# Hybrid gated delta-rule and softmax attention block with gated output projection

A Trainium2 kernel in raw Bass, and a series of changes to it. Each change is traced through the code, then its result is given.

SP streams weight tiles from HBM into the four slots of `raw`; ScalarE rounds each tile but the first, which VectorE rounds, into `w_hi`, VectorE puts the remainder of each tile but the first, whose remainder GpSimd computes, into `w_lo`, and TensorE multiplies both parts into PSUM banks. ScalarE and VectorE each run the step loop `for S in range(3 * OUT0)`, 288 steps, in which the decay gates, key and value fronts, triangular solves and per-head stages are placed at fixed steps. GpSimd computes small norm terms and moves blocks through DRAM. In the tail four 512-column results stand in `bank[2]` to `bank[5]`; ScalarE squares them for the norm, VectorE multiplies them by `post`, scales them and adds the input `x`, and SP stores `res`. Each engine has its own instruction stream, and explicit semaphores alone order the engines.

## The inputs

The reference program's inputs, by name, type and shape:

~~~text
x: float32 [1, 256, 1024]
norm_pre_w: float32 [1024]
w_in: float32 [1024, 10256]
b_gate: float32 [2048]
conv_w: float32 [4, 3072]
dn_a_log: float32 [8]
dn_dt_bias: float32 [8]
dn_onorm_w: float32 [128]
rel_bias: float32 [32, 8]
w_branch: float32 [2, 1024, 1024]
w_out: float32 [1024, 1024]
norm_post_w: float32 [1024]
~~~

## The kernel

This version passes the check below. Parts that the changes do not touch are left out, as marked.

~~~python
from contextlib import ExitStack
import numpy as np
import concourse.bass as bass
from concourse import mybir
F32 = mybir.dt.float32
F32R = mybir.dt.float32r
ALU = mybir.AluOpType
ACT = mybir.ActivationFunctionType
AX_X = mybir.AxisListType.X
P = 128
HALF = P // 2
D = 1024
SEQ = 256
NC = SEQ // P
KT = D // P
HEADS = 8
EPS = 1e-6
NEG_INF = -1e30
BUCKETS, MAX_DIST = 32, 2048
SCALE = float(P) ** -0.5
CONV = 4
BLK = 32
NBLK = P // BLK
SLOTS = 4
LEAD = 2
WARM = 7
FIRST = "KVKKVKKVKKVKVVVV"
K_TILES = [n for n, kind in enumerate(FIRST) if kind == "K"]
V_TILES = [n for n, kind in enumerate(FIRST) if kind == "V"]
EARLY = 12
GATES_A = len(FIRST)
HEAD0 = GATES_A + EARLY
PER_HEAD = 6
GATES_B = HEAD0 + HEADS * PER_HEAD
BRANCH0 = GATES_B + 2 * KT - EARLY
OUT0 = BRANCH0 + 2 * KT
TILES = OUT0 + KT
A0, A_STRIDE = 3 * HEAD0, 3 * PER_HEAD
U0, W0, UW_STRIDE = 99, 114, 18
TOKENS = {10: 0, 16: 1, 19: 2, 24: 3, 27: 4, 32: 5, 35: 6, 41: 7}
SIM = {28: 0, 29: 1, 30: 2, 31: 3, 36: 4, 37: 5, 42: 6, 43: 7}
E0 = 26
GATE_ROWS = [(60, 61), (72, 73), (88, 91), (3 * BRANCH0, 3 * BRANCH0 + 1)]
GATE_TANH = [62, 74, 94, 3 * BRANCH0 + 3]
M_TURN = 3 * BRANCH0 + 40
PAIRS = BLK // 2
STEPS = 18
SUB_AT = [56, 57, 57, 59, 60, 62, 63, 65, 66, 68, 71, 71, 72, 74, 75, 77, 79, 80]
COL_Q, COL_K, COL_V, COL_ZA = 0, D, 2 * D, 3 * D
COL_BD = 4 * D
COL_B = COL_BD + 2 * HEADS
HEAD_COLS = [COL_Q, COL_V, COL_B + D, COL_B, COL_ZA, COL_B + 3 * D]
COL_VB = COL_B + 2 * D
COL_GATE = COL_B + 4 * D
R_PRE, R_ON, ROWS = CONV * 24, CONV * 24 + 8, CONV * 24 + 9
C_ID, C_ONE, C_TRI, C_ALL = (P * i for i in range(4))
BIAS_W = 384
# ... lines 58 to 73 left out
def build(nc, x, norm_pre_w, w_in, b_gate, conv_w, dn_a_log, dn_dt_bias, dn_onorm_w, rel_bias, w_branch, w_out,
          norm_post_w, consts, onehot, out):
    with ExitStack() as ctx:
        def sb(name, shape, dt=F32):
            return ctx.enter_context(nc.sbuf_tensor(name, shape, dt))
        def sem(name):
            return ctx.enter_context(nc.semaphore(name))
        banks = ctx.enter_context(nc.psum_tensor("banks", [P, 8 * 512], F32))
# ... lines 82 to 143 left out
        def two(start):
            return sub[:, start:start + 256].rearrange("p (c n) -> p c n", c=NC)
# ... lines 146 to 164 left out
        bias_rows = nc.dram_tensor("bias_rows", [HEADS, BIAS_W], F32, kind="Internal").ap()
        g_rows = nc.dram_tensor("g_rows", [HEADS, SEQ], F32, kind="Internal").ap()
        m_blocks = nc.dram_tensor("m_blocks", [HEADS * NC, NBLK, BLK, BLK], F32, kind="Internal").ap()
        t_blocks = nc.dram_tensor("t_blocks", [HEADS * NC, NBLK, BLK, BLK], F32, kind="Internal").ap()
# ... lines 169 to 246 left out
        s_m_lo = sem("s_m_lo")
        s_mdiag = sem("s_mdiag")
        s_lac = sem("s_lac")
        s_mx = sem("s_mx")
        s_nk = sem("s_nk")
        s_nmx = sem("s_nmx")
        s_o0_p = sem("s_o0_p")
        s_o1_p = sem("s_o1_p")
        s_o_f = sem("s_o_f")
        s_o_p = sem("s_o_p")
        s_o_r = sem("s_o_r")
        s_o_sq = sem("s_o_sq")
        s_o_t = sem("s_o_t")
        s_o_w = sem("s_o_w")
        s_on = sem("s_on")
        s_oo = sem("s_oo")
        s_ot_p = sem("s_ot_p")
        s_out = sem("s_out")
        s_pexp = sem("s_pexp")
# ... lines 266 to 328 left out
        def _(sp):
            for c in range(NC):
                sp.dma_start(xin[:, c, :], x[0, c * P:(c + 1) * P, :]).then_inc(s_x_in[c], 16)
            sp.dma_start(cst[:, 0:P], consts[:, 0:P]).then_inc(s_ident, 16)
            sp.dma_start(rows[0:R_PRE, :], conv_w.rearrange("k (t p) -> (k t) p", p=P)).then_inc(s_rows, 16)
            sp.dma_start(rows[R_PRE:R_ON, :], norm_pre_w.rearrange("(t p) -> t p", p=P)).then_inc(s_rows, 16)
            sp.dma_start(rows[R_ON:ROWS, :], dn_onorm_w.rearrange("(t p) -> t p", p=P)).then_inc(s_rows, 16)
            def load(n, t, src):
                if t % 2 == 0 and not (isinstance(n, int) and n < SLOTS):
                    sp.wait_ge(s_lo, n)
                slot = t % SLOTS
                sp.dma_start(raw[:, slot, :].rearrange("p (k n) -> p k n", k=src.shape[1]), src).then_inc(s_raw[slot], 16)
            def w_tile(col):
                return w_in[:, col:col + P].rearrange("(k p) n -> p k n", p=P)
# ... lines 343 to 354 left out
            first_load(0)
            sp.dma_start(hot, onehot).then_inc(s_hot, 16)
            sp.dma_start(relb[0:BUCKETS, :], rel_bias).then_inc(s_hot, 16)
            first_load(1)
            sp.dma_start(cst[:, P:], consts[:, P:]).then_inc(s_cst, 16)
            sp.dma_start(wbd[:], w_in[:, COL_BD:COL_B].rearrange("(k p) n -> p k n", p=P)).then_inc(s_bd_w, 16)
            sp.dma_start(alog[:], dn_a_log.rearrange("(a n) -> a n", a=1).to_broadcast([P, HEADS])).then_inc(s_small, 16)
            sp.dma_start(dtb[:], dn_dt_bias.rearrange("(a n) -> a n", a=1).to_broadcast([P, HEADS])).then_inc(s_small, 16)
            for n in range(2, len(FIRST)):
                first_load(n)
                if n == 12:
                    sp.wait_ge(s_bd_p, 1)
                    for group in range(3):
                        part = b_gate[512 * group:512 * group + 512].rearrange("(a n) -> a n", a=1)
                        sp.dma_start(early_rows[group], part.to_broadcast([P, 512])).then_inc(s_rows_e, 16)
            for g in range(EARLY):
                gate_load(GATES_A + g, g // 4, g % 4)
# ... lines 372 to 377 left out
            for t in range(2 * KT):
                half, branch, q = t // 4 % 2, 1 - t // 8, t % 4
                group_load(BRANCH0 + t, w_branch[branch][256 * q:256 * q + 256, 512 * half:512 * half + 512])
            sp.wait_ge(s_pv_p, HEADS)
            sp.dma_start(post, norm_post_w.rearrange("(a n) -> a n", a=1).to_broadcast([P, D])).then_inc(s_post, 16)
            for k in range(KT):
                load(OUT0 + k, OUT0 + k, w_out[k * P:(k + 1) * P, :].rearrange("p (k n) -> p k n", k=1))
            for c in range(NC):
                load(TILES + c, TILES + c, x[0, c * P:(c + 1) * P, :].rearrange("p (k n) -> p k n", k=1))
            for c in range(NC):
                for e in range(2):
                    cols = slice(512 * e, 512 * e + 512)
                    sp.wait_ge(s_o_f, 2 * c + e + 1)
                    sp.dma_start(out[0, c * P:(c + 1) * P, cols], res[:, c, cols]).then_inc(s_out, 16)
            sp.wait_ge(s_out, 32 * NC)
        @block.gpsimd
        def _(pool):
            pool.memset(relb[BUCKETS:BUCKETS + 1, :], NEG_INF).then_inc(s_relb, 1)
            pool.wait_ge(s_relb, 1)
            pool.memset(tiny[:, 8:12], -0.5).then_inc(s_pre_r, 1)
            pool.wait_ge(s_pre_r, 1)
            pool.memset(power[:, 0], 0.5).then_inc(s_power, 1)
            pool.memset(power[:, 1], -1.0).then_inc(s_power, 1)
            pool.wait_ge(s_power, 2)
            pool.wait_ge(s_pre_sq[0], 1)
            pool.tensor_scalar(tiny[:, 0:1], tiny[:, 0:1], 1.0, EPS, ALU.mult, ALU.add).then_inc(s_pre_r, 1)
            pool.wait_ge(s_pre_sq[1], 2)
            pool.tensor_tensor(tiny[:, 1:2], tiny[:, 1:2], tiny[:, 4:5], ALU.add).then_inc(s_pre_r, 1)
            pool.wait_ge(s_pre_r, 3)
            pool.tensor_tensor(tiny[:, 2:4], tiny[:, 0:2], tiny[:, 8:10], ALU.pow).then_inc(s_pre_r, 1)
            pool.wait_ge(s_pre_r, 4)
            pool.wait_ge(s_hi, 1)
# ... lines 410 to 442 left out
            def store_blocks():
                pool.wait_ge(s_la, 8)
                for b in range(NBLK):
                    part = slice(BLK * b, BLK * b + BLK)
                    pool.dma_start(m_blocks[0:8, b].rearrange("a r n -> r a n"),
                                   la_all[part, 0:4, :, part].rearrange("p h c n -> p (h c) n")
                                   ).then_inc(s_M_out, 16)
# ... lines 450 to 515 left out
            def o_norm(g):
                pool.wait_ge(s_so, 2 * g + 2)
                pool.tensor_tensor(so[:, 2:4], so[:, 0:2], rnq[:, g % 2, :], ALU.add).then_inc(s_f, 1)
                pool.wait_ge(s_f, 2 * g + 1)
                pool.tensor_tensor(so[:, 6:8], so[:, 2:4], tiny[:, 8:10], ALU.pow).then_inc(s_f, 1)
                pool.wait_ge(s_f, 2 * g + 2)
            def compact(g):
# ... lines 523 to 532 left out
            for g in range(HEADS):
# ... lines 534 to 539 left out
                    q_norm(g + 1)
                if g + 2 < HEADS:
                    compact(g + 2)
            pool.memset(tiny[:, 14:15], 4 * EPS).then_inc(s_pre_c, 1)
            pool.wait_ge(s_pre_c, 1)
            for c in range(NC):
                pool.wait_ge(s_o_sq, 2 * c + 1)
                pool.tensor_tensor(tiny[:, 28 + c:29 + c], tiny[:, 24 + 2 * c:25 + 2 * c], tiny[:, 14:15],
                                   ALU.add).then_inc(s_o_t, 1)
                pool.wait_ge(s_o_t, 2 * c + 1)
                pool.wait_ge(s_o_sq, 2 * c + 2)
                pool.tensor_tensor(tiny[:, 28 + c:29 + c], tiny[:, 28 + c:29 + c],
                                   tiny[:, 25 + 2 * c:26 + 2 * c], ALU.add).then_inc(s_o_t, 1)
                pool.wait_ge(s_o_t, 2 * c + 2)
                pool.tensor_tensor(tiny[:, 30 + c:31 + c], tiny[:, 28 + c:29 + c], tiny[:, 8:9],
                                   ALU.pow).then_inc(s_o_r, 1)
                pool.wait_ge(s_o_r, c + 1)
        @block.scalar
        def _(sa):
            ac = nc.scalar.activation
            def split_hi(n, t, turn):
                sa.wait_ge(s_raw[t % SLOTS], 16 * turn)
                if not (isinstance(n, int) and n < SLOTS):
                    sa.wait_ge(s_tile, n - SLOTS + 1)
                nc.scalar.copy(w_hi[:, t % SLOTS, :], raw[:, t % SLOTS, :]).then_inc(s_hi, 1)
            sa.wait_ge(s_x_in[0], 16)
            ac(flat_bias[:, 0:D], xin[:, 0, :], ACT.Square, scale=D ** -0.5, accum_out=tiny[:, 0:1]).then_inc(s_pre_sq[0], 1)
            sa.wait_ge(s_x_in[1], 16)
            ac(flat_bias[:, D:D + D // 2], xin[:, 1, 0:D // 2], ACT.Square, scale=D ** -0.5,
               accum_out=tiny[:, 1:2]).then_inc(s_pre_sq[1], 1)
            sa.wait_ge(s_pre_r, 4)
            ac(xn[:, 0, 0:D // 2], xin[:, 0, 0:D // 2], ACT.Copy, scale=tiny[:, 2:3]).then_inc(s_pre_x[0], 1)
            ac(xn[:, 1, D // 2:], xin[:, 1, D // 2:], ACT.Copy, scale=tiny[:, 3:4]).then_inc(s_pre_x[1], 1)
            sa.wait_ge(s_vec, 1)
            for k in range(KT):
                sa.wait_ge(s_hT, k + 1)
                ac(h_hi[:, k, :], x_T[k], ACT.Copy, scale=vec[:, R_PRE + k:R_PRE + k + 1]).then_inc(s_h_hi, 1)
            sa.wait_ge(s_hi, 1)
            split_hi(1, 1, 1)
            sa.wait_ge(s_bd_w, 16)
            nc.scalar.copy(wbd2[:, :, 0:2 * HEADS], wbd[:]).then_inc(s_bd_hi, 1)
            def gates(S):
                if S == 7:
                    sa.wait_ge(s_bd, 1)
                    ac(gt[:, 0], bd[:, :, 0:HEADS], ACT.Tanh, scale=0.5).then_inc(s_ga, 1)
                    sa.wait_ge(s_gv, 2)
                    ac(gt[:, 2], gt[:, 1], ACT.Abs).then_inc(s_ga, 1)
                    sa.wait_ge(s_ga, 2)
                    ac(gt[:, 3], gt[:, 2], ACT.Exp, scale=-1.0).then_inc(s_ga, 1)
                    sa.wait_ge(s_small, 32)
                    ac(tiny[:, 16:24], alog[:], ACT.Exp).then_inc(s_ga, 1)
                    sa.wait_ge(s_gs, 1)
                    ac(gt[:, 5], gt[:, 4], ACT.Ln).then_inc(s_ga, 1)
                elif S == 13:
                    sa.wait_ge(s_gc, 3)
                    ac(tab[:, 7, :], tab[:, 5, :], ACT.Exp).then_inc(s_tab, 1)
                    ac(tab[:, 8, :], gt[:, 9, 0], ACT.Exp).then_inc(s_tab, 1)
            def decay(i):
                h, c = i // NC, i % NC
                sa.wait_ge(s_Em, h // 4 + 1)
                ac(E_all[:, h, c, :], E_all[:, h, c, :], ACT.Exp, bias=ng[:, c, h:h + 1]).then_inc(s_E, 1)
            def key_front(j, s):
                a = j % 2
                if s == 0:
                    sa.wait_ge(s_tile, K_TILES[j] + 1)
                    if j >= 2:
                        sa.wait_ge(s_kact, j - 1)
                    ac(acc[:, a, :], bank[a][:, 0:SEQ], ACT.Copy, scale=tap(CONV - 1, 1, j)).then_inc(s_tap0, 1)
                elif s == 2:
                    sa.wait_ge(s_tap, 3 * j + 3)
                    ac(tacc[:, a, :], acc[:, a, :], ACT.Tanh, scale=0.5).then_inc(s_tanh, 1)
            def key_tokens(j):
                sa.wait_ge(s_kt_p, j + 1)
                ps = bD[:, 0:256]
                for c in range(NC):
                    if j or c:
                        sa.wait_ge(s_ksq, 2 * j + c)
                    ac(junk[:, 0:P], ps[:, P * c:P * c + P], ACT.Square,
                       accum_out=ssqk[:, c, j:j + 1]).then_inc(s_ksq, 1)
                nc.scalar.copy(k0_all[:, j, :], ps[:, 0:P]).then_inc(s_k0, 1)
            def value_front(i):
                group, c = i // NC, i % NC
                if c == 0:
                    sa.wait_ge(s_vg_p, group + 1)
                else:
                    sa.wait_ge(s_tile, V_TILES[4 * group + 3] + 1)
                nc.scalar.copy(vtok_all[:, c, 512 * group:512 * group + 512],
                               ((bE, bF), (bB, bE))[group][c]).then_inc(s_vtok, 1)
            def store_blocks():
                sa.wait_ge(s_la, 16)
                for b in range(NBLK):
                    part = slice(BLK * b, BLK * b + BLK)
                    sa.dma_start(m_blocks[8:16, b].rearrange("a r n -> r a n"),
                                   la_all[part, 4:8, :, part].rearrange("p h c n -> p (h c) n")
                                   ).then_inc(s_M_out2, 16)
            def load_blocks():
                sa.wait_ge(s_M_out2, 16 * NBLK)
# ... lines 637 to 640 left out
            def gate_tanh(group):
                sa.wait_ge(s_gate_b, 2 * group + 2)
                ac(th[group], th[group], ACT.Tanh, scale=0.5).then_inc(s_gate_th, 1)
            def m_parts(half, b):
                sa.wait_ge(s_m_turned, half + 1)
                k = 4 * half + 2 * b
                nc.scalar.copy(m_hi[:, k:k + 2, :], m_banks[half][b].rearrange("p (k n) -> p k n", k=2)).then_inc(s_m_hi, 1)
            def front(h, s):
                n = HEAD0 + PER_HEAD * h + s // 3 - 1
                t, ps = s // 3 - 1, bank[n % 2][:, 0:SEQ]
                if s == 8:
                    sa.wait_ge(s_tap, 24 + 6 * h + 6)
                    ac(tacc[:], acc[:], ACT.Tanh, scale=0.5).then_inc(s_tanh, 1)
                if s % 3:
                    return
                sa.wait_ge(s_tile, n + 1)
                if t < 2:
                    if t == 0:
                        sa.wait_ge(s_kact, HEADS)
                        if h:
                            sa.wait_ge(s_act, h)
                    ac(acc[:, t, :], ps, ACT.Copy, scale=tap(CONV - 1, 2 * t, h)).then_inc(s_tap0, 1)
                elif t < 4:
                    if t == 2 and h:
                        sa.wait_ge(s_sc_p, h)
                    nc.scalar.copy(bT[:, t - 2, :], ps).then_inc(s_bT, 1)
                else:
                    if h:
                        sa.wait_ge(s_gz, 2 * (h - 1) + t - 3)
                    ac(tz[:, t - 4, :], ps, ACT.Tanh, scale=0.5).then_inc(s_tz, 1)
            def stage_a(g, s):
                vb = vb2[:, g % 2]
                if s == 13:
# ... lines 674 to 677 left out
                    for c in range(NC):
                        ac(vb[:, c, :], bA[:, P * c:P * c + P], ACT.Copy, scale=tab[:, 2 + c, g:g + 1]).then_inc(s_vb, 1)
                    sa.wait_ge(s_q_p, g + 1)
                    if g:
# ... lines 682 to 692 left out
                elif s == 19:
                    sa.wait_ge(s_rsum, g + 1)
                    ac(sc[:, 0:256], sc[:, 0:256], ACT.Copy, scale=mx[:, 6:7]).then_inc(s_pn, 1)
                    ac(sc[:, 256:384], sc[:, 256:384], ACT.Copy, scale=mx[:, 7:8]).then_inc(s_pn, 1)
                elif s == 22:
                    sa.wait_ge(s_pt_p, g + 1)
                    nc.scalar.copy(pt[:], bB[:, 0:BIAS_W]).then_inc(s_pt, 1)
                elif s == 26:
                    sa.wait_ge(s_yb32, g + 1)
                    nc.scalar.copy(y_hi[:, 1, g:g + 1, :], one(y32[:, 1, :])).then_inc(s_yhi_b, 1)
            def stage_w(g, s):
                if s == 1:
                    sa.wait_ge(s_v0_p, g + 1)
                    ac(v0d, bE[:, 0:P], ACT.Copy, scale=tab[:, 6, g:g + 1]).then_inc(s_v0, 1)
                    ac(v0, bE[:, 0:P], ACT.Copy, scale=tab[:, 0, g:g + 1]).then_inc(s_v0, 1)
                elif s == 4:
                    sa.wait_ge(s_s1_p, g + 1)
                    nc.scalar.copy(s1, bE[:, 0:P]).then_inc(s_s1, 1)
                elif s == 5:
                    sa.wait_ge(s_oo, 2 * g + 1)
                    if g:
                        sa.wait_ge(s_so, 2 * g)
                    ac(junk[:, 256:384], oo[:, 0, :], ACT.Square, scale=P ** -0.5, accum_out=so[:, 0:1]).then_inc(s_so, 1)
                elif s == 7:
                    sa.wait_ge(s_qs_p, g + 1)
                    ac(qs, bF[:, P:2 * P], ACT.Copy, scale=tab[:, 7, g:g + 1]).then_inc(s_qs, 1)
                elif s == 10:
                    sa.wait_ge(s_v1_p, g + 1)
                    ac(v1, bE[:, 0:P], ACT.Copy, scale=tab[:, 1, g:g + 1]).then_inc(s_v1, 1)
                elif s == 14:
                    sa.wait_ge(s_oo, 2 * g + 2)
                    sa.wait_ge(s_so, 2 * g + 1)
                    ac(junk[:, 256:384], oo[:, 1, :], ACT.Square, scale=P ** -0.5,
                       accum_out=so[:, 1:2]).then_inc(s_so, 1)
                elif s == 16:
                    sa.wait_ge(s_f, 2 * g + 2)
                    for c in range(NC):
                        ac(on[:, c, :], oo[:, c, :], ACT.Copy, scale=so[:, 6 + c:7 + c]).then_inc(s_on, 1)
                elif s == 20:
                    sa.wait_ge(s_ya32, g + 1)
                    nc.scalar.copy(y_hi[:, 0, g:g + 1, :], one(y32[:, 0, :])).then_inc(s_yhi_a, 1)
            for S in range(3 * OUT0):
                n, part = S // 3, S % 3
                gates(S)
                for j in range(HEADS):
                    key_front(j, S - 3 * K_TILES[j] - 3)
                if S - 1 in TOKENS:
                    key_tokens(TOKENS[S - 1])
                if E0 <= S < E0 + HEADS:
                    decay(2 * (S - E0))
                    decay(2 * (S - E0) + 1)
                for group in range(2):
                    done = 3 * V_TILES[4 * group + 3] + 3
                    if S in (done, done + 1):
                        value_front(2 * group + S - done)
                for g in range(HEADS):
                    stage_w(g, S - W0 - UW_STRIDE * g)
                    stage_a(g, S - A0 - A_STRIDE * g)
                    if 3 <= S - A0 - A_STRIDE * g < 3 + A_STRIDE:
                        front(g, S - A0 - A_STRIDE * g)
                if S == 47:
                    store_blocks()
                elif S == 50:
                    load_blocks()
# ... lines 757 to 764 left out
                split_hi(OUT0 + k + LEAD, k + LEAD, (OUT0 + k + LEAD) // SLOTS + 1)
                if k == 2:
                    for b in range(2):
                        m_parts(1, b)
            for b in range(2 * NC):
                sa.wait_ge(s_o_p, b + 1)
                ac(squares, bank[2 + b], ACT.Square, scale=D ** -0.5,
                   accum_out=tiny[:, 24 + b:25 + b]).then_inc(s_o_sq, 1)
                sa.wait_ge(s_o_sq, b + 1)
        @block.vector
        def _(ve):
            v = nc.vector
            def split_lo(n, t):
                ve.wait_ge(s_hi, n + 1)
                if not (isinstance(n, int) and n < SLOTS):
                    ve.wait_ge(s_tile, n - SLOTS + 1)
                cols = slice(0, D)
                v.tensor_tensor(w_lo[:, t % SLOTS, cols], raw[:, t % SLOTS, cols],
                                w_hi[:, t % SLOTS, cols].bitcast(F32), ALU.subtract).then_inc(s_lo, 1)
            v.memset(acc[:, 0, :], 0.0).then_inc(s_zero, 1)
            ve.wait_ge(s_x_in[1], 16)
            v.tensor_tensor_reduce(flat_bias[:, D + D // 2:2 * D], xin[:, 1, D // 2:],
                                   xin[:, 1, D // 2:], 1.0 / D, EPS, ALU.mult, ALU.add, tiny[:, 4:5]).then_inc(s_pre_sq[1], 1)
            ve.wait_ge(s_vec_p, 1)
            v.tensor_copy(vec[:], bank[7][:, 0:ROWS]).then_inc(s_vec, 1)
            ve.wait_ge(s_pre_r, 4)
            v.tensor_scalar(xn[:, 1, 0:D // 2], xin[:, 1, 0:D // 2], tiny[:, 3:4], None, ALU.mult).then_inc(s_pre_x1a, 1)
            v.tensor_scalar(xn[:, 0, D // 2:], xin[:, 0, D // 2:], tiny[:, 2:3], None, ALU.mult).then_inc(s_pre_x0b, 1)
            ve.wait_ge(s_raw[0], 16)
            v.tensor_copy(w_hi[:, 0, :], raw[:, 0, :]).then_inc(s_hi, 1)
            ve.wait_ge(s_vec, 1)
            def first_lo(n, half, signal):
                cols = slice(D // 2 * half, D // 2 * half + D // 2)
                ve.wait_ge(s_hi, n + 1)
                v.tensor_tensor(w_lo[:, n, cols], raw[:, n, cols], w_hi[:, n, cols].bitcast(F32),
                                ALU.subtract).then_inc(signal, 1)
# ... lines 801 to 803 left out
                                       in1=h_hi[:, k, :].bitcast(F32), op0=ALU.mult, op1=ALU.subtract).then_inc(s_h_lo, 1)
            ve.wait_ge(s_lo, 2)
            first_lo(1, 0, s_lo)
            ve.wait_ge(s_bd_hi, 1)
            v.tensor_tensor(wbd2[:, :, 2 * HEADS:], wbd[:], wbd2[:, :, 0:2 * HEADS].bitcast(F32),
                            ALU.subtract).then_inc(s_bd_s, 1)
            first_lo(1, 1, s_lo)
            v.tensor_scalar(won[:], vec[:, R_ON:R_ON + 1], -0.5, None, ALU.mult).then_inc(s_vec, 1)
            def gates(S):
                if S == 5:
                    ve.wait_ge(s_bd_m, 1)
                    v.tensor_copy(bd_T, bA[0:4 * HEADS, 0:SEQ]).then_inc(s_bd_t, 1)
                elif S == 7:
                    ve.wait_ge(s_bd_p, 1)
                    sums = bA[:, 256:256 + 4 * NC * HEADS].rearrange("p (c n) -> p c n", c=NC)
                    v.tensor_copy(bd_lo[:], sums[:, :, 2 * HEADS:]).then_inc(s_bd_c, 1)
                    ve.wait_ge(s_bd_c, 1)
                    v.tensor_tensor(bd[:], sums[:, :, 0:2 * HEADS], bd_lo[:], ALU.add).then_inc(s_bd, 1)
                    ve.wait_ge(s_bd, 1)
                    ve.wait_ge(s_small, 32)
                    for c in range(NC):
                        v.tensor_tensor(gt[:, 1, c], bd[:, c, HEADS:], dtb[:], ALU.add).then_inc(s_gv, 1)
                    ve.wait_ge(s_bias_p, 1)
                    v.tensor_copy(brow, bC[0:HEADS, 0:BIAS_W]).then_inc(s_brow, 1)
                elif S == 9:
                    ve.wait_ge(s_ga, 5)
                    ve.wait_ge(s_gs, 7)
                    for c in range(NC):
                        v.tensor_tensor(gt[:, 5, c], gt[:, 5, c], tiny[:, 24:32], ALU.mult).then_inc(s_gv, 1)
                    ve.wait_ge(s_gs, 9)
                    ve.wait_ge(s_gv, 4)
                    v.tensor_tensor(tab[:, 9:11, :], gt[:, 5], gt[:, 7], ALU.add).then_inc(s_g, 2)
                elif S == 12:
                    ve.wait_ge(s_gc_p, 1)
                    v.tensor_copy(grow[:], bB[0:HEADS, 0:SEQ]).then_inc(s_grow, 1)
                    v.tensor_copy(tab[:, 4:6, :], bA[:, 0:16].rearrange("p (c n) -> p c n", c=NC)).then_inc(s_gc, 1)
                    ve.wait_ge(s_gc, 1)
                    v.tensor_tensor(gt[:, 9, 0], bA[:, 16:24], tab[:, 4, :], ALU.subtract).then_inc(s_gc, 1)
                    v.tensor_scalar(ng[:], tab[:, 4:6, :], -1.0, None, ALU.mult).then_inc(s_gc, 1)
            def conv(ps, a, w, h, base, taps):
# ... lines 844 to 848 left out
            def key_front(j, s):
                a = j % 2
                if s == 0:
                    ve.wait_ge(s_tap0, j + 1)
                    conv(bank[a], a, 1, j, 3 * j, (1, 2))
                elif s == 1:
                    conv(bank[a], a, 1, j, 3 * j, (3,))
                elif s == 3:
                    ve.wait_ge(s_tanh, j + 1)
                    v.scalar_tensor_tensor(out=kT_all[:, j, :], in0=tacc[:, a, :], scalar=1.0, in1=acc[:, a, :],
                                           op0=ALU.add, op1=ALU.mult).then_inc(s_kact, 1)
            def similarity(j):
                if j % 2 == 0:
                    ve.wait_ge(s_sig, j + 1)
                ve.wait_ge(s_E, 2 * j + 2)
                ve.wait_ge(s_G_p, j + 1)
                for c in range(NC):
                    ps = (bA, bC)[j % 2][:, P * c:P * c + P]
                    v.scalar_tensor_tensor(out=la_all[:, j, c, :], in0=ps, scalar=tab[:, c, j:j + 1],
                                           in1=E_all[:, j, c, :], op0=ALU.mult, op1=ALU.mult).then_inc(s_la, 1)
            def blocks(start, size):
                return sub[:, start:start + 2 * 528].rearrange("p (b x) -> p b x", b=2)[:, :, 0:size]
            def substitution(i):
                if i == 0:
                    ve.wait_ge(s_M_in, 32)
                    ve.wait_ge(s_M_in2, 32)
                    ve.wait_ge(s_t_init, 3)
                    v.memset(m0[:, 0:D:BLK + 1], 0.0).then_inc(s_mdiag, 1)
                    ve.wait_ge(s_mdiag, 1)
                    pairs = blocks(32, 448).rearrange("p b (q r k) -> p b q r k", r=2, k=BLK)
                    above = blocks(34, 462).rearrange("p b (q x) -> p b q x", x=66)[:, :, :, 0:1]
                    share = products[:, 0:2 * 7 * 16].rearrange("p (b q k) -> p b q k", b=2, k=16)
                    v.tensor_tensor(share, pairs[:, :, :, 1, 0:16], above.to_broadcast([P, 2, 7, 16]),
                                    ALU.mult).then_inc(s_mdiag, 1)
                    ve.wait_ge(s_mdiag, 2)
                    v.tensor_tensor(pairs[:, :, :, 0, 0:16], pairs[:, :, :, 0, 0:16], share, ALU.add).then_inc(s_mdiag, 1)
                    ve.wait_ge(s_mdiag, 3)
                    v.memset(m0[:, 0:D:BLK + 1], 1.0).then_inc(s_mdiag, 1)
                    ve.wait_ge(s_mdiag, 4)
                else:
                    ve.wait_ge(s_sub, 2 * i)
                if i in (8, 9):
                    low, count, m, cols, k, width = 0, 16, 4 * i - 24, 4, 16, 8 * i - 56
                else:
                    b, q = (1, i) if i < 8 else (0, i - 10)
                    low, count = (16 * b + 13 - 2 * q, 2) if q < 7 else (16 * b, 1)
                    m, k = low // 2, low
                    cols, width = PAIRS - m, 16 * b + 16 - low
                term = products[:, 0:count * cols * width].rearrange("p (r m k) -> p r m k", r=count, m=cols)
                rows_m = m0.rearrange("p (r a k) -> p r a k", r=BLK, a=1)[:, low:low + count, :, k:k + width]
                solved = t0.rearrange("p (a m) k -> p a m k", a=1)[:, :, m:m + cols, k:k + width]
                shape = [P, count, cols, width]
                v.tensor_tensor(term, solved.to_broadcast(shape), rows_m.to_broadcast(shape), ALU.mult).then_inc(s_sub, 1)
                ve.wait_ge(s_sub, 2 * i + 1)
                v.tensor_reduce(t0.rearrange("p m k -> p k m")[:, low:low + count, m:m + cols], term, AX_X,
                                ALU.add).then_inc(s_sub, 1)
# ... lines 905 to 925 left out
            def stage_a(g, s):
                at = at2[:, g % 2]
                if s == 16:
                    ve.wait_ge(s_A_p, g + 1)
                    if g >= 2:
                        ve.wait_ge(s_o1_p, g - 1)
                    v.tensor_tensor(at, chunks(bA[:, 0:256]), E_all[:, g], ALU.mult).then_inc(s_A, 1)
                    ve.wait_ge(s_sc_p, g + 1)
                    if g == 0:
# ... lines 935 to 963 left out
            def stage_u(g, s):
                U, T = u2[g % 2], T_all[:, g]
# ... lines 966 to 1001 left out
            def stage_w(g, s):
                if s == 4:
                    ve.wait_ge(s_o0_p, g + 1)
                    v.tensor_copy(oo[:, 0, :], bF[:, 0:P]).then_inc(s_oo, 1)
                elif s == 7:
                    ve.wait_ge(s_ks_p, g + 1)
                    ve.wait_ge(s_vb, 2 * g + 2)
                    v.scalar_tensor_tensor(out=r1, in0=bE[:, 0:P], scalar=tab[:, 7, g:g + 1], in1=vb2[:, g % 2, 1, :],
                                           op0=ALU.mult, op1=ALU.add).then_inc(s_r1, 1)
                elif s == 13:
                    ve.wait_ge(s_o1_p, g + 1)
                    ve.wait_ge(s_qs, g + 1)
                    v.tensor_tensor(oo[:, 1, :], bF[:, 0:P], qs, ALU.add).then_inc(s_oo, 1)
                elif s == 19:
                    ve.wait_ge(s_ot_p, g + 1)
                    if g:
                        ve.wait_ge(s_ylo_a, g)
                    ve.wait_ge(s_gz, 2 * g + 1)
                    v.scalar_tensor_tensor(out=y32[:, 0, :], in0=bF[:, 0:SEQ], scalar=won[:], in1=gza[:, g % 2, :],
                                           op0=ALU.mult, op1=ALU.mult).then_inc(s_ya32, 1)
                elif s == 21:
                    ve.wait_ge(s_yhi_a, g + 1)
                    v.tensor_tensor(y_lo[:, 0, g:g + 1, :], one(y32[:, 0, :]),
                                    y_hi[:, 0, g:g + 1, :].bitcast(F32), ALU.subtract).then_inc(s_ylo_a, 1)
            def gate_front(group, c):
# ... lines 1027 to 1032 left out
                else:
                    ve.wait_ge(s_tile, GATES_A + 4 * group + 4 if group < 3 else BRANCH0)
                v.tensor_tensor(th[group][:, c, :], gate_banks[group][c], early_rows[group] if group < 3 else late_rows,
                                ALU.add).then_inc(s_gate_b, 1)
            def branch_done(group, c):
                if c == 0:
                    ve.wait_ge(s_branch_p, group + 1)
                else:
                    ve.wait_ge(s_tile, BRANCH0 + 4 * group + 4)
            def second_branch(half):
                ve.wait_ge(s_gate_th, (3, 4)[half])
# ... lines 1044 to 1063 left out
                    v.tensor_tensor(m_lo[:, k:k + 2, :], m_banks[half][b].rearrange("p (k n) -> p k n", k=2),
                                    m_hi[:, k:k + 2, :].bitcast(F32), ALU.subtract).then_inc(s_m_lo, 1)
            for S in range(3 * OUT0):
                n, part = S // 3, S % 3
                gates(S)
                for j in range(HEADS):
                    key_front(j, S - 3 * K_TILES[j] - 3)
                if S in SIM:
                    similarity(SIM[S])
                for g in range(HEADS):
                    stage_w(g, S - W0 - UW_STRIDE * g)
                    stage_u(g, S - U0 - UW_STRIDE * g)
                    stage_a(g, S - A0 - A_STRIDE * g)
                    if 3 <= S - A0 - A_STRIDE * g < 3 + A_STRIDE:
                        front(g, S - A0 - A_STRIDE * g)
                for i in range(STEPS):
                    if SUB_AT[i] == S:
                        substitution(i)
                for group in range(4):
# ... lines 1083 to 1093 left out
            first_branch(1)
            for k in range(KT - LEAD):
                split_lo(OUT0 + k + LEAD, k + LEAD)
                if k == 2:
                    m_rest(1)
            ve.wait_ge(s_post, 16)
            for c in range(NC):
                for e in range(2):
                    cols = slice(512 * e, 512 * e + 512)
                    ve.wait_ge(s_o_sq, 2 * c + e + 1)
                    v.tensor_tensor(res[:, c, cols], bank[2 + 2 * c + e], post[:, cols], ALU.mult).then_inc(s_o_w, 1)
                ve.wait_ge(s_o_w, 2 * c + 2)
                ve.wait_ge(s_o_r, c + 1)
                ve.wait_ge(s_raw[c], 16 * (TILES // SLOTS + 1))
                for e in range(2):
                    cols = slice(512 * e, 512 * e + 512)
                    v.scalar_tensor_tensor(out=res[:, c, cols], in0=res[:, c, cols], scalar=tiny[:, 30 + c:31 + c],
                                           in1=raw[:, c, cols], op0=ALU.mult, op1=ALU.add).then_inc(s_o_f, 1)
        @block.tensor
        def _(pe):
            mm = nc.tensor.matmul
            tp = nc.tensor.transpose
            pe.wait_ge(s_zero, 1)
            for n in range(WARM):
                if n == WARM - 1:
# ... lines 1119 to 1139 left out
            def gates(S):
                if S == 4:
                    pe.wait_ge(s_bd_s, 1)
                    pe.wait_ge(s_h_lo, KT)
                    for k in range(KT):
                        for h_part in (h_hi, h_lo):
                            last = mm(bA[0:4 * HEADS, 0:SEQ], wbd2[:, k, :], h_part[:, k, :],
                                      start=k == 0 and h_part is h_hi, stop=k == KT - 1 and h_part is h_lo)
                    last.then_inc(s_bd_m, 1)
                elif S == 6:
                    pe.wait_ge(s_bd_t, 1)
                    for c in range(NC):
                        last = tp(bA[:, 256 + 4 * HEADS * c:256 + 4 * HEADS * (c + 1)], bd_T[:, P * c:P * c + P],
                                  ident[0:4 * HEADS, 0:4 * HEADS])
                    last.then_inc(s_bd_p, 1)
                elif S == 12:
                    pe.wait_ge(s_g, 2)
                    pe.wait_ge(s_brow, 1)
                    pe.wait_ge(s_cst, 16)
                    for c in range(NC):
                        mm(bB[0:HEADS, P * c:P * c + P], tab[:, 9 + c, :], tri, start=True, stop=True)
                    mm(bA[:, 0:16], tri, tab[:, 9:11, :], start=True, stop=True)
                    mm(bA[:, 16:32], ones, tab[:, 9:11, :], start=True, stop=True).then_inc(s_gc_p, 1)
            def first_tile():
                ps = bank[0][:, 0:SEQ]
# ... lines 1165 to 1300 left out
            def similarity(j):
                if j >= 2:
                    pe.wait_ge(s_la, 2 * (j - 1))
                else:
                    pe.wait_ge(s_gc, 3)
                for c in range(NC):
                    k = kT_all[:, j, P * c:P * c + P]
                    last = mm((bA, bC)[j % 2][:, P * c:P * c + P], k, k, start=True, stop=True)
                last.then_inc(s_G_p, 1)
# ... lines 1310 to 1349 left out
            def stage_u(g, s):
                U, T = u2[g % 2], T_all[:, g]
                if s == 3:
                    pe.wait_ge(s_lac, 2 * g + 2)
                    pe.wait_ge(s_turned, g + 1)
                    if g:
                        pe.wait_ge(s_u, 6 * g)
                    else:
                        pe.wait_ge(s_gate_b, 6)
                    mm(bD[:, 0:P], lac[:, g % 2, 0, :],
                       T.rearrange("p c (b x) -> p c b x", b=2)[:, :, :, 0:BLK], start=True, stop=True).then_inc(s_x_p, 1)
                elif s == 6:
                    pe.wait_ge(s_x, 5 * g + 3)
                    mm(bD[:, P:2 * P], xl[:, 0, :], U.rearrange("p c (b x) -> p c b x", b=2)[:, :, :, BLK:HALF],
                       start=True, stop=True).then_inc(s_d_p, 1)
                elif s == 9:
                    pe.wait_ge(s_u12, 2 * g + 2)
                    mm(bD[:, 2 * P:3 * P], lac[:, g % 2, 1, :], T[:, :, 0:HALF], start=True, stop=True).then_inc(s_x_p, 1)
                elif s == 12:
                    pe.wait_ge(s_x, 5 * g + 5)
                    pe.wait_ge(s_u, 6 * g + 4)
                    mm(bD[:, 3 * P:4 * P], xl[:, 1, :], U[:, :, HALF:], start=True, stop=True).then_inc(s_d_p, 1)
            def stage_w(g, s):
                U, at, vb, p = u2[g % 2], at2[:, g % 2], vb2[:, g % 2], g % 2
                if s == 0:
                    pe.wait_ge(s_u, 6 * g + 6)
                    pe.wait_ge(s_vb, 2 * g + 2)
                    if g == 0:
                        pe.wait_ge(s_gate_b, 4)
                    mm(bE[:, 0:P], U[:, 0, :], vb[:, 0, :], start=True, stop=True).then_inc(s_v0_p, 1)
                elif s == 3:
                    pe.wait_ge(s_v0, 2 * g + 2)
                    mm(bE[:, 0:P], k0_all[:, g, :], v0d, start=True, stop=True).then_inc(s_s1_p, 1)
                    pe.wait_ge(s_A, g + 1)
                    if g:
                        pe.wait_ge(s_ya32, g)
                    mm(bF[:, 0:P], at[:, 0, :], v0, start=True, stop=True).then_inc(s_o0_p, 1)
                elif s == 6:
                    pe.wait_ge(s_s1, g + 1)
                    mm(bE[:, 0:P], kT_all[:, g, P:2 * P], s1, start=True, stop=True).then_inc(s_ks_p, 1)
                    pe.wait_ge(s_oo, 2 * g + 1)
                    mm(bF[:, P:2 * P], act[:, p, 0, P:2 * P], s1, start=True, stop=True).then_inc(s_qs_p, 1)
                elif s == 9:
                    pe.wait_ge(s_r1, g + 1)
                    mm(bE[:, 0:P], U[:, 1, :], r1, start=True, stop=True).then_inc(s_v1_p, 1)
                elif s == 12:
                    pe.wait_ge(s_v1, g + 1)
                    pe.wait_ge(s_qs, g + 1)
                    mm(bF[:, 0:P], at[:, 1, :], v1, start=True, stop=True).then_inc(s_o1_p, 1)
                elif s == 18:
                    pe.wait_ge(s_on, 2 * g + 2)
                    pe.wait_ge(s_oo, 2 * g + 2)
                    for c in range(NC):
                        last = tp(bF[:, P * c:P * c + P], on[:, c, :], ident)
                    last.then_inc(s_ot_p, 1)
# ... lines 1405 to 1458 left out
_INS = ['x', 'norm_pre_w', 'w_in', 'b_gate', 'conv_w', 'dn_a_log', 'dn_dt_bias', 'dn_onorm_w', 'rel_bias',
        'w_branch', 'w_out', 'norm_post_w']
def kernel(**inputs):
# ... lines 1462 to 1466 left out
    for name, a in [(n, np.ascontiguousarray(inputs[n])) for n in _INS] + [("consts", consts), ("onehot", onehot)]:
        arrays[f"in_{name}_dram"] = a
        args.append(nc.dram_tensor(f"in_{name}_dram", a.shape, mybir.dt.from_np(a.dtype), kind="ExternalInput").ap())
    args.append(nc.dram_tensor("out_0_dram", (1, SEQ, D), F32, kind="ExternalOutput").ap())
# ... lines 1471 to 1474 left out
~~~

## The check

Each version is built for the chip and then run in the instruction-level simulator with its race detector on. The run must end, and the outputs must be finite and agree with the reference within bounds. A version can fail by a data race (a PSUM bank conflict among them), a semaphore race, a deadlock, NaN or inf, wrong values, a read of memory that it has not written, or a refusal by the build. The simulator fills memory that was never written with NaN and refuses most reads of bytes that still belong to an earlier tile.

## Change 1, to the kernel above

~~~diff
--- before.py
+++ after.py
@@ -253,6 +253,9 @@
         s_o0_p = sem("s_o0_p")
         s_o1_p = sem("s_o1_p")
         s_o_f = sem("s_o_f")
+        s_o_d = sem("s_o_d")
+        s_o_m = sem("s_o_m")
+        s_o_e = sem("s_o_e")
         s_o_p = sem("s_o_p")
         s_o_r = sem("s_o_r")
         s_o_sq = sem("s_o_sq")
@@ -388,6 +391,8 @@
                 for e in range(2):
                     cols = slice(512 * e, 512 * e + 512)
                     sp.wait_ge(s_o_f, 2 * c + e + 1)
+                    if c == 1 and e == 1:
+                        sp.wait_ge(s_o_e, 1)
                     sp.dma_start(out[0, c * P:(c + 1) * P, cols], res[:, c, cols]).then_inc(s_out, 16)
             sp.wait_ge(s_out, 32 * NC)
         @block.gpsimd
@@ -546,14 +551,13 @@
                 pool.wait_ge(s_o_sq, 2 * c + 1)
                 pool.tensor_tensor(tiny[:, 28 + c:29 + c], tiny[:, 24 + 2 * c:25 + 2 * c], tiny[:, 14:15],
                                    ALU.add).then_inc(s_o_t, 1)
-                pool.wait_ge(s_o_t, 2 * c + 1)
-                pool.wait_ge(s_o_sq, 2 * c + 2)
-                pool.tensor_tensor(tiny[:, 28 + c:29 + c], tiny[:, 28 + c:29 + c],
-                                   tiny[:, 25 + 2 * c:26 + 2 * c], ALU.add).then_inc(s_o_t, 1)
-                pool.wait_ge(s_o_t, 2 * c + 2)
-                pool.tensor_tensor(tiny[:, 30 + c:31 + c], tiny[:, 28 + c:29 + c], tiny[:, 8:9],
+                pool.wait_ge(s_o_d, c + 1)
+                pool.tensor_tensor(tiny[:, 30 + c:31 + c], tiny[:, 16 + c:17 + c], tiny[:, 8:9],
                                    ALU.pow).then_inc(s_o_r, 1)
                 pool.wait_ge(s_o_r, c + 1)
+            pool.wait_ge(s_o_m, 1)
+            pool.wait_ge(s_raw[1], 16 * (TILES // SLOTS + 1))
+            pool.tensor_tensor(res[:, 1, D - 256:], res[:, 1, D - 256:], raw[:, 1, D - 256:], ALU.add).then_inc(s_o_e, 1)
         @block.scalar
         def _(sa):
             ac = nc.scalar.activation
@@ -771,6 +775,9 @@
                 ac(squares, bank[2 + b], ACT.Square, scale=D ** -0.5,
                    accum_out=tiny[:, 24 + b:25 + b]).then_inc(s_o_sq, 1)
                 sa.wait_ge(s_o_sq, b + 1)
+            sa.wait_ge(s_o_w, 4)
+            sa.wait_ge(s_o_r, 2)
+            ac(res[:, 1, D - 256:], res[:, 1, D - 256:], ACT.Copy, scale=tiny[:, 31:32]).then_inc(s_o_m, 1)
         @block.vector
         def _(ve):
             v = nc.vector
@@ -1100,13 +1107,17 @@
             for c in range(NC):
                 for e in range(2):
                     cols = slice(512 * e, 512 * e + 512)
-                    ve.wait_ge(s_o_sq, 2 * c + e + 1)
+                    ve.wait_ge(s_o_p, 2 * c + e + 1)
                     v.tensor_tensor(res[:, c, cols], bank[2 + 2 * c + e], post[:, cols], ALU.mult).then_inc(s_o_w, 1)
+                ve.wait_ge(s_o_sq, 2 * c + 2)
+                ve.wait_ge(s_o_t, c + 1)
+                v.tensor_tensor(tiny[:, 16 + c:17 + c], tiny[:, 28 + c:29 + c], tiny[:, 25 + 2 * c:26 + 2 * c],
+                                ALU.add).then_inc(s_o_d, 1)
                 ve.wait_ge(s_o_w, 2 * c + 2)
                 ve.wait_ge(s_o_r, c + 1)
                 ve.wait_ge(s_raw[c], 16 * (TILES // SLOTS + 1))
                 for e in range(2):
-                    cols = slice(512 * e, 512 * e + 512)
+                    cols = slice(512 * e, D - 256 if c and e else 512 * e + 512)
                     v.scalar_tensor_tensor(out=res[:, c, cols], in0=res[:, c, cols], scalar=tiny[:, 30 + c:31 + c],
                                            in1=raw[:, c, cols], op0=ALU.mult, op1=ALU.add).then_inc(s_o_f, 1)
         @block.tensor
~~~

The change lets VectorE multiply by `post` on `s_o_p` instead of `s_o_sq`, moves one norm addition to it, and finishes the last 256 columns of `res` on ScalarE and GpSimd. Two things are to be checked: whether VectorE's reads of `bank[2 + 2 * c + e]` stay apart from ScalarE's `Square` reads of that bank, and whether `s_o_e` covers every late write before the last store.

At `c = 0, e = 0` VectorE runs `ve.wait_ge(s_o_p, 2 * c + e + 1)`, a wait for 1, and then reads the 512 columns of `bank[2]`. ScalarE's loop at `b = 0` runs `sa.wait_ge(s_o_p, b + 1)`, also a wait for 1, and its `Square` reads the same bank. One increment of `s_o_p` releases both engines. VectorE's wait `ve.wait_ge(s_o_sq, 2 * c + 2)` stands after both multiplies, and ScalarE's `sa.wait_ge(s_o_w, 4)` stands after all four squares, so neither separates the reads. The Trainium skill's page "PSUM — Partial Sum Buffer" counts two reads by different engines in one bank and quadrant as a collision that returns wrong data.

For the last store, VectorE's second piece ends at column `D - 256`. ScalarE scales the remaining 256 columns and raises `s_o_m`; GpSimd waits for it, adds `raw` and raises `s_o_e`. SP waits for `s_o_f` at 4 and `s_o_e` at 1, which covers every late write. The unordered reads of `bank[2]` remain.

Verdict: it fails with a data race.

Result: the version failed with a data race.

~~~text
PsumBankConflict: PSUM bank conflict (core 0): Activation READ(banks) and the earlier DVE READ(banks) both use PSUM bank 2, partitions 0-31, and nothing orders them: the earlier instruction is DVE instruction #543 and engine Activation is only synchronized with DVE instructions through #542. Two engines may not access one 2048-byte PSUM bank within the same 32-partition quadrant at the same time, reads included and whether or not their bytes overlap (here partitions 0-127 on DVE and 0-127 on Activation): the bank is one single-ported RAM per partition and the hardware does not arbitrate. On trn2 the NEFF runs to completion and NRT reports TRAINIUM_NC_ERROR_TYPE_PSUM_COLLISION (NRT_EXEC_COMPLETED_WITH_ERR, code 1004), a colliding read can return corrupted data and a colliding Activation or DVE write is mostly dropped; measured for every pairing of a PE write, an Activation read or write and a DVE read or write in one block, clean across quadrants and across banks. Order the two with a semaphore wait, or put them on different banks. (neuron-cc's scheduler fences such pairs, in a pass concourse does not run; Tile serializes the accesses to each PSUM bank.)
[cut]
~~~

## Change 2, to the kernel above

~~~diff
--- before.py
+++ after.py
@@ -579,7 +579,10 @@
             sa.wait_ge(s_bd_w, 16)
             nc.scalar.copy(wbd2[:, :, 0:2 * HEADS], wbd[:]).then_inc(s_bd_hi, 1)
             def gates(S):
-                if S == 7:
+                if S == 5:
+                    sa.wait_ge(s_bd_m, 1)
+                    nc.scalar.copy(bd_T, bA[0:4 * HEADS, 0:SEQ]).then_inc(s_bd_t, 1)
+                elif S == 7:
                     sa.wait_ge(s_bd, 1)
                     ac(gt[:, 0], bd[:, :, 0:HEADS], ACT.Tanh, scale=0.5).then_inc(s_ga, 1)
                     sa.wait_ge(s_gv, 2)
@@ -617,14 +620,12 @@
                     ac(junk[:, 0:P], ps[:, P * c:P * c + P], ACT.Square,
                        accum_out=ssqk[:, c, j:j + 1]).then_inc(s_ksq, 1)
                 nc.scalar.copy(k0_all[:, j, :], ps[:, 0:P]).then_inc(s_k0, 1)
-            def value_front(i):
-                group, c = i // NC, i % NC
+            def value_front(c):
                 if c == 0:
-                    sa.wait_ge(s_vg_p, group + 1)
+                    sa.wait_ge(s_vg_p, 2)
                 else:
-                    sa.wait_ge(s_tile, V_TILES[4 * group + 3] + 1)
-                nc.scalar.copy(vtok_all[:, c, 512 * group:512 * group + 512],
-                               ((bE, bF), (bB, bE))[group][c]).then_inc(s_vtok, 1)
+                    sa.wait_ge(s_tile, V_TILES[7] + 1)
+                nc.scalar.copy(vtok_all[:, c, 512:], (bB, bE)[c]).then_inc(s_vtok, 1)
             def store_blocks():
                 sa.wait_ge(s_la, 16)
                 for b in range(NBLK):
@@ -741,10 +742,9 @@
                 if E0 <= S < E0 + HEADS:
                     decay(2 * (S - E0))
                     decay(2 * (S - E0) + 1)
-                for group in range(2):
-                    done = 3 * V_TILES[4 * group + 3] + 3
-                    if S in (done, done + 1):
-                        value_front(2 * group + S - done)
+                done = 3 * V_TILES[7] + 3
+                if S in (done, done + 1):
+                    value_front(S - done)
                 for g in range(HEADS):
                     stage_w(g, S - W0 - UW_STRIDE * g)
                     stage_a(g, S - A0 - A_STRIDE * g)
@@ -810,10 +810,7 @@
             first_lo(1, 1, s_lo)
             v.tensor_scalar(won[:], vec[:, R_ON:R_ON + 1], -0.5, None, ALU.mult).then_inc(s_vec, 1)
             def gates(S):
-                if S == 5:
-                    ve.wait_ge(s_bd_m, 1)
-                    v.tensor_copy(bd_T, bA[0:4 * HEADS, 0:SEQ]).then_inc(s_bd_t, 1)
-                elif S == 7:
+                if S == 7:
                     ve.wait_ge(s_bd_p, 1)
                     sums = bA[:, 256:256 + 4 * NC * HEADS].rearrange("p (c n) -> p c n", c=NC)
                     v.tensor_copy(bd_lo[:], sums[:, :, 2 * HEADS:]).then_inc(s_bd_c, 1)
@@ -866,6 +863,12 @@
                     ps = (bA, bC)[j % 2][:, P * c:P * c + P]
                     v.scalar_tensor_tensor(out=la_all[:, j, c, :], in0=ps, scalar=tab[:, c, j:j + 1],
                                            in1=E_all[:, j, c, :], op0=ALU.mult, op1=ALU.mult).then_inc(s_la, 1)
+            def value_front(c):
+                if c == 0:
+                    ve.wait_ge(s_vg_p, 1)
+                else:
+                    ve.wait_ge(s_tile, V_TILES[3] + 1)
+                v.tensor_copy(vtok_all[:, c, 0:512], (bE, bF)[c]).then_inc(s_vtok, 1)
             def blocks(start, size):
                 return sub[:, start:start + 2 * 528].rearrange("p (b x) -> p b x", b=2)[:, :, 0:size]
             def substitution(i):
@@ -1070,6 +1073,9 @@
                     key_front(j, S - 3 * K_TILES[j] - 3)
                 if S in SIM:
                     similarity(SIM[S])
+                done = 3 * V_TILES[3] + 3
+                if S in (done, done + 1):
+                    value_front(S - done)
                 for g in range(HEADS):
                     stage_w(g, S - W0 - UW_STRIDE * g)
                     stage_u(g, S - U0 - UW_STRIDE * g)
~~~

The change moves the `bd_T` copy from VectorE to ScalarE, and the two copies of the first value group from ScalarE to VectorE. Two things are to be checked: whether each wait on `s_vtok`, now incremented by two engines, still implies the copies its reader needs, and whether ScalarE's `bd_T` copy is ordered after the matmuls into `bA` and before the transposes.

`V_TILES[3]` is 10 and `V_TILES[7]` is 15, so VectorE copies `bE` and `bF` at steps 33 and 34, behind waits on `s_vg_p` for 1 and `s_tile` for 11, and ScalarE copies the second group at steps 48 and 49. At step 47 ScalarE's `store_blocks` runs `sa.wait_ge(s_la, 16)`. The sixteenth increment of `s_la` comes from VectorE's `similarity(7)` at step 43, queued behind both value copies. The Trainium skill's page "TensorE: Matmul & The Clock Gate" states that VectorE is strict FIFO and that matmuls complete in program order. Increments 1 and 2 of `s_vtok` therefore remain the first group and 3 and 4 the second, so any count names the same copies.

ScalarE's `bd_T` copy waits for `s_bd_m`, carried by the last of 16 matmuls into `bA[0:4 * HEADS, 0:SEQ]`. It alone raises `s_bd_t`, since VectorE's copy is gone. PE runs `pe.wait_ge(s_bd_t, 1)` before the transposes read `bd_T` and write `bA`, and VectorE reads `bA` after `s_bd_p`. The copy lies between matmuls and transposes.

Verdict: it passes the check.

Result: the version passed the check.

## Change 3, to the kernel above

~~~diff
--- before.py
+++ after.py
@@ -253,6 +253,9 @@
         s_o0_p = sem("s_o0_p")
         s_o1_p = sem("s_o1_p")
         s_o_f = sem("s_o_f")
+        s_o_d = sem("s_o_d")
+        s_o_m = sem("s_o_m")
+        s_o_e = sem("s_o_e")
         s_o_p = sem("s_o_p")
         s_o_r = sem("s_o_r")
         s_o_sq = sem("s_o_sq")
@@ -388,6 +391,8 @@
                 for e in range(2):
                     cols = slice(512 * e, 512 * e + 512)
                     sp.wait_ge(s_o_f, 2 * c + e + 1)
+                    if c == 1 and e == 1:
+                        sp.wait_ge(s_o_e, 1)
                     sp.dma_start(out[0, c * P:(c + 1) * P, cols], res[:, c, cols]).then_inc(s_out, 16)
             sp.wait_ge(s_out, 32 * NC)
         @block.gpsimd
@@ -546,14 +551,13 @@
                 pool.wait_ge(s_o_sq, 2 * c + 1)
                 pool.tensor_tensor(tiny[:, 28 + c:29 + c], tiny[:, 24 + 2 * c:25 + 2 * c], tiny[:, 14:15],
                                    ALU.add).then_inc(s_o_t, 1)
-                pool.wait_ge(s_o_t, 2 * c + 1)
-                pool.wait_ge(s_o_sq, 2 * c + 2)
-                pool.tensor_tensor(tiny[:, 28 + c:29 + c], tiny[:, 28 + c:29 + c],
-                                   tiny[:, 25 + 2 * c:26 + 2 * c], ALU.add).then_inc(s_o_t, 1)
-                pool.wait_ge(s_o_t, 2 * c + 2)
-                pool.tensor_tensor(tiny[:, 30 + c:31 + c], tiny[:, 28 + c:29 + c], tiny[:, 8:9],
+                pool.wait_ge(s_o_d, c + 1)
+                pool.tensor_tensor(tiny[:, 30 + c:31 + c], tiny[:, 16 + c:17 + c], tiny[:, 8:9],
                                    ALU.pow).then_inc(s_o_r, 1)
                 pool.wait_ge(s_o_r, c + 1)
+            pool.wait_ge(s_o_m, 1)
+            pool.wait_ge(s_raw[1], 16 * (TILES // SLOTS + 1))
+            pool.tensor_tensor(res[:, 1, D - 256:], res[:, 1, D - 256:], raw[:, 1, D - 256:], ALU.add).then_inc(s_o_e, 1)
         @block.scalar
         def _(sa):
             ac = nc.scalar.activation
@@ -771,6 +775,9 @@
                 ac(squares, bank[2 + b], ACT.Square, scale=D ** -0.5,
                    accum_out=tiny[:, 24 + b:25 + b]).then_inc(s_o_sq, 1)
                 sa.wait_ge(s_o_sq, b + 1)
+            sa.wait_ge(s_o_w, 4)
+            sa.wait_ge(s_o_r, 2)
+            ac(res[:, 1, D - 256:], res[:, 1, D - 256:], ACT.Copy, scale=tiny[:, 31:32]).then_inc(s_o_m, 1)
         @block.vector
         def _(ve):
             v = nc.vector
@@ -1101,12 +1108,16 @@
                 for e in range(2):
                     cols = slice(512 * e, 512 * e + 512)
                     ve.wait_ge(s_o_sq, 2 * c + e + 1)
+                    if e:
+                        ve.wait_ge(s_o_t, c + 1)
+                        v.tensor_tensor(tiny[:, 16 + c:17 + c], tiny[:, 28 + c:29 + c],
+                                        tiny[:, 25 + 2 * c:26 + 2 * c], ALU.add).then_inc(s_o_d, 1)
                     v.tensor_tensor(res[:, c, cols], bank[2 + 2 * c + e], post[:, cols], ALU.mult).then_inc(s_o_w, 1)
                 ve.wait_ge(s_o_w, 2 * c + 2)
                 ve.wait_ge(s_o_r, c + 1)
                 ve.wait_ge(s_raw[c], 16 * (TILES // SLOTS + 1))
                 for e in range(2):
-                    cols = slice(512 * e, 512 * e + 512)
+                    cols = slice(512 * e, D - 256 if c and e else 512 * e + 512)
                     v.scalar_tensor_tensor(out=res[:, c, cols], in0=res[:, c, cols], scalar=tiny[:, 30 + c:31 + c],
                                            in1=raw[:, c, cols], op0=ALU.mult, op1=ALU.add).then_inc(s_o_f, 1)
         @block.tensor
~~~

The change moves one norm addition from GpSimd to VectorE through `tiny[:, 16 + c:17 + c]`, and finishes the last 256 columns of `res` on ScalarE and GpSimd. Two things are to be checked: whether the waits on `s_o_t`, `s_o_d` and `s_o_r` order every access to `tiny` without a cycle, and whether `s_o_m` and `s_o_e` order the scaling, addition and store of those columns.

ScalarE's squares write `tiny` columns 24 to 27 and raise `s_o_sq` to 4. GpSimd waits for `2 * c + 1`, writes column `28 + c` and raises `s_o_t`. At `e = 1` VectorE has waited for `s_o_sq` at `2 * c + 2` and `s_o_t` at `c + 1`; it adds columns `28 + c` and `25 + 2 * c` into `16 + c` and raises `s_o_d`. GpSimd waits for that, writes column `30 + c` and raises `s_o_r`, which VectorE awaits before scaling. The older ScalarE write of `tiny[:, 16:24]` precedes VectorE's `ve.wait_ge(s_ga, 5)` at step 9. Each signal in the chain needs only earlier ones, and the squares need none of them, so no circle forms.

ScalarE's scaling follows its four squares and waits for `s_o_w` at 4 and `s_o_r` at 2. It raises `s_o_m`; GpSimd waits for that and for `raw`, adds, and raises `s_o_e`. VectorE's last piece is columns 512 to 767, disjoint from 768 to 1023. SP's last store waits for `s_o_f` at 4 and `s_o_e` at 1, so both parts have landed.

Verdict: it passes the check.

Result: the version passed the check.

## Change 4, on top of change 3

~~~diff
--- before.py
+++ after.py
@@ -391,8 +391,6 @@
                 for e in range(2):
                     cols = slice(512 * e, 512 * e + 512)
                     sp.wait_ge(s_o_f, 2 * c + e + 1)
-                    if c == 1 and e == 1:
-                        sp.wait_ge(s_o_e, 1)
                     sp.dma_start(out[0, c * P:(c + 1) * P, cols], res[:, c, cols]).then_inc(s_out, 16)
             sp.wait_ge(s_out, 32 * NC)
         @block.gpsimd
~~~

The change removes SP's wait on `s_o_e` before the store of the second half of `res[:, 1]`, leaving the wait on `s_o_f`. Two things are to be checked: whether the remaining waits order that store after GpSimd's addition into `res[:, 1, D - 256:]`, and whether the other three stores read only columns that their own `s_o_f` counts cover.

At `c = 1, e = 1` SP stores columns 512 to 1023 of `res[:, 1]`, and its remaining wait is `sp.wait_ge(s_o_f, 2 * c + e + 1)`, a wait for 4. The fourth increment of `s_o_f` comes from VectorE's `scalar_tensor_tensor`, whose slice ends at `D - 256`, so it vouches for columns 512 to 767. Columns 768 to 1023 are scaled by ScalarE, which raises `s_o_m`, and then written by GpSimd's addition, which raises `s_o_e`. VectorE waits for neither signal before raising `s_o_f`, and no line now waits for `s_o_e`. After `s_o_r` reaches 2, VectorE can finish both pieces while ScalarE and GpSimd still work, and the store may send columns without `raw` added. ScalarE's scaling is unordered against the store as well, but GpSimd's addition follows it and is the last writer that the store meets.

The other three stores wait for `s_o_f` at 1, 2 and 3. For `c = 0` both slices are full halves, and for `c = 1, e = 0` the slice is columns 0 to 511, all finished by VectorE. They are covered; the last store races with GpSimd's write.

Verdict: it fails with a data race.

Result: the version failed with a data race.

~~~text
RaceCondition: Single-core race (core 0)
READ(xin) without proper synchronization with prior op WRITE(xin) which is Pool instruction #114, but this READ is only synchronized with Pool instructions through #113. The current op is SDMA packets on HWDGE queue of SP (qSPDynamicHW) engines 0,1,2,3,4,5,6,7,8,9,10,11,12,13,14,15 (#125 on engine 0).
Prior Instruction I-480 :  PL TensorTensor wait:S[s_raw1]>=432 out=[dt.float32@xin_set+1792:[[2048, 128], [1, 256]]] in=[dt.float32@xin_set+1792:[[2048, 128], [1, 256]], dt.float32@raw_set+1792:[[4096, 128], [1, 256]]] op=AluOpType.add  update:S[s_o_e]++1
[cut]
~~~
